# A change to a kernel

A Trainium2 kernel in Tile. Each change is traced through the code before it is run; then its result is given, and at the end why.

## The inputs

From the reference program:

~~~python
D_MODEL = 1024
BATCH = 1
SEQ = 256
DEPTH = 2
GRID_W = 64
CTX_LEN = 256
N_MOD = 6
EPS = 1e-6
N_BRANCH = 4
BRANCH_W = D_MODEL // N_BRANCH
FN_GROUPS = 4
FN_GW = BRANCH_W // FN_GROUPS
RW_HD = 64
RW_HEADS = BRANCH_W // RW_HD
RW_DECAY_RANK = 32
RW_ICL_RANK = 32
RW_GATE_RANK = 64
RW_COLS = 3 * BRANCH_W + RW_DECAY_RANK + RW_ICL_RANK + RW_GATE_RANK
RW_DECAY_SCALE = math.exp(-0.5)
RW_GN_EPS = 64e-5
DN_HD = 64
DN_HEADS = BRANCH_W // DN_HD
DN_CONV = 5
DN_CHUNK = 64
S5_GW = 16
S5_GROUPS = BRANCH_W // S5_GW
S5_STATE = 64
N_EXPERTS = 16
N_EXPERT_GROUPS = 4
EXPERTS_PER_GROUP = N_EXPERTS // N_EXPERT_GROUPS
TOP_K = 2
D_EXPERT = 256
IN_SIZES = (BRANCH_W, RW_COLS, 3 * BRANCH_W, BRANCH_W, 2 * DN_HEADS, 2 * DN_HEADS, BRANCH_W, N_BRANCH * D_MODEL)
N_IN = sum(IN_SIZES)
RW_SIZES = (BRANCH_W, BRANCH_W, BRANCH_W, RW_DECAY_RANK, RW_ICL_RANK, RW_GATE_RANK)
kernel_name = "hybrid_parallel_mixer_moe_trunk"
~~~

## The kernel

This version passes the check below. Parts that the changes do not touch are left out, as marked.

~~~python
import math
import numpy as np
import concourse.bass as bass
import concourse.tile as tile
from concourse import mybir
from concourse._compat import with_exitstack
F32 = mybir.dt.float32
F32R = mybir.dt.float32r
I32 = mybir.dt.int32
BF16 = mybir.dt.bfloat16
U32 = mybir.dt.uint32
AF = mybir.ActivationFunctionType
OP = mybir.AluOpType
AX = mybir.AxisListType
PSUM = bass.MemoryType.PSUM
D = 1024
T = 512
NJ = 8
HALF = 256
Q = 64
COL_FN, COL_RW, COL_QKV, COL_DG, COL_DA, COL_S5, COL_GATE = 0, 256, 1152, 1920, 2176, 2192, 2448
N_IN = 6544
DECAY = math.exp(-0.5)
EPS = 1e-6
GN_EPS = 64e-5
def host_consts():
    c = {}
    i = np.arange(128)
    c["ident"] = np.eye(128)
    c["blk64"] = (i[:, None] // 64 == i[None, :] // 64) * 1.0
    j = np.arange(64)
    strict0 = (j[:, None] < j[None, :]) * 1.0
    incl0 = (j[:, None] <= j[None, :]) * 1.0
    c["rwmask0"] = np.tile(np.concatenate([strict0, incl0], 1), (2, 1))
    c["rwmask1"] = np.tile(np.concatenate([strict0.T, incl0.T], 1), (2, 1))
# ... lines 36 to 52 left out
    dft = np.concatenate([dft[:128], dft[128:], c64, s64], 1).astype(np.float32)
    return big, dft, cols
PRM = [("rw_mu", 14), ("rw_w0", 4), ("rw_a0", 4), ("rw_k_k", 2), ("rw_k_a", 2), ("rw_r_k", 2),
       ("dn_conv", 30), ("s5_b_glu", 2), ("dn_norm_g", 1), ("s5_d", 2)]
PACK = PRM + [("c", 16), ("norm1_g", 8), ("norm2_g", 8), ("s5_lam", 32), ("s5_log_step", 16), ("dn_ab", 16),
              ("router_w", 128), ("router_b", 16)]
NPK = sum(n for _, n in PACK)
WIDE = [("w_ab", 128), ("rw_up", 512), ("s5_bc", 1024)]
TILES = list(range(COL_FN, COL_DA, 128)) + list(range(COL_S5, N_IN, 128))
def host_layout(a):
    a = {n: np.asarray(x) for n, x in a.items()}
    every = lambda v: np.broadcast_to(v.reshape(1, -1), (128, v.size))
    packs = []
    for L in range(2):
        p = {n: a[n][L].reshape(-1, 128).T for n, _ in PRM if n != "dn_norm_g"}
        p["dn_norm_g"] = np.concatenate([a["dn_norm_g"][L]] * 2)[:, None]
        p["c"] = np.concatenate([a["c"][0].reshape(128, 8), a["c_ctx"].reshape(128, 8)], 1)
        for n in ("norm1_g", "norm2_g"):
            p[n] = a[n][L].reshape(128, 8)
        p["s5_lam"] = np.concatenate([a[n][L].transpose(0, 2, 1).reshape(128, 16) for n in ("s5_lam_re", "s5_lam_im")], 1)
        p["s5_log_step"] = np.repeat(a["s5_log_step"][L], 64, 0)
        p["dn_ab"] = np.concatenate([every(a[n][L]) for n in ("dn_dt_bias", "dn_a_log")], 1)
        p["router_w"] = a["router_w"].reshape(128, 128)
        p["router_b"] = every(a["router_b"])
        p["w_ab"] = a["w_in"][L].reshape(128, 8, N_IN)[:, :, COL_DA:COL_DA + 16].reshape(128, 128)
        up = [a[n][L].transpose(1, 0, 2).reshape(32, 512) for n in ("rw_w_up", "rw_a_up")]
        g = a["rw_g_up"][L]
        p["rw_up"] = np.concatenate(up + [np.concatenate([g, np.zeros_like(g)], 1)], 0)
        b = [a[n][L].transpose(0, 2, 1, 3).reshape(128, 256) for n in ("s5_b_re", "s5_b_im")]
        c = [a[n][L].transpose(0, 3, 1, 2).reshape(128, 256) for n in ("s5_c_re", "s5_c_im")]
        p["s5_bc"] = np.concatenate(b + c, 1)
        for n, w in PACK + WIDE:
            assert p[n].shape == (128, w), n
        packs.append(np.concatenate([p[n] for n, _ in PACK + WIDE], 1))
    w = a["w_in"].reshape(2, 128, 8, N_IN)
    w = np.stack([w[..., c:c + 128].reshape(2, 128, 1024) for c in TILES], 1)
    w13 = np.stack([a["moe_w1"].reshape(2, 16, 128, 8, 256), a["moe_w3"].reshape(2, 16, 128, 8, 256)], 4)
    return {"prm": np.stack(packs), "w_tile": w, "moe_w13": w13.reshape(2, 16, 128, 4096)}
NFIX = 3520
SIZES = [n for n, m in zip((2048, 1024, 512), (2, 43, 3)) for _ in range(m)]
class K:
    pass
def make(tc, ctx, A):
    k = K()
    k.tc, k.nc, k.A = tc, tc.nc, A
    nc = k.nc
    k.cst = ctx.enter_context(tc.tile_pool(name="cst", bufs=1))
    k.wk = ctx.enter_context(tc.tile_pool(name="wk", bufs=1))
    k.ps = ctx.enter_context(tc.tile_pool(name="ps", bufs=1, space=PSUM))
    _, _, cols = host_consts()
    n = max(b for a, b in cols.values())
    k.fixed = k.cst.tile([128, NFIX], F32, name="fixed")
    k.used, k.kept, k.nrs, k.placed = 0, {}, 0, 0
    k.cbig = fix(k, n)
    nc.sync.dma_start(k.cbig, A["kc"])
    k.c = {m: k.cbig[:, a:b] for m, (a, b) in cols.items()}
    k.ident = k.c["ident"]
    k.cs64 = fix(k, 256)
    nc.scalar.dma_start(k.cs64, A["dft"][:, 1024:1280])
# ... lines 112 to 121 left out
def fix(k, n):
    k.used += n
    assert k.used <= NFIX
    return k.fixed[:, k.used - n:k.used]
def keep(k, name, shape, dt=F32):
    if name not in k.kept:
        n = math.prod(shape[1:])
        k.kept[name] = fix(k, n if dt != BF16 else (n + 1) // 2).bitcast(dt)
    t = k.kept[name]
    if len(shape) == 3:
        t = t.rearrange("p (a b) -> p a b", b=shape[2])
    elif len(shape) == 4:
        t = t.rearrange("p (a b c) -> p a b c", b=shape[2], c=shape[3])
    return t
PTAG = {"ss": "dd", "gemm": "gg", "gate": "gg", "ada": "gg"}
PCAP = {"rr": 2, "rY": 1, "dd": 3, "gg": 2}
def psum(k, tag):
    tag = PTAG.get(tag, tag)
    return k.ps.tile([128, 512], F32, tag=tag, name=tag, bufs=PCAP[tag])
def t4(k, shape, name, dt=F32):
    n = math.prod(shape[1:])
    o = PLAN[k.placed]
    k.placed += 1
    t = k.wk.tile([128, SIZES[o]], F32, tag="p%d" % o, name=name, bufs=1)[:shape[0], :n].bitcast(dt)
    if len(shape) > 2:
        names = "abcdef"[:len(shape) - 1]
        t = t.rearrange("p (%s) -> p %s" % (" ".join(names), " ".join(names)), **dict(zip(names[1:], shape[2:])))
    return t
def split(k, raw, name):
    hi, lo = [t4(k, list(raw.shape), name, F32R) for _ in range(2)]
    k.nc.scalar.copy(hi, raw)
    k.nc.vector.tensor_tensor(lo, raw, hi.bitcast(F32), op=OP.subtract)
    return hi, lo
def mm3(k, p, a, b, start, stop, **kw):
    for n, (x, y) in enumerate(((a[0], b[0]), (a[0], b[1]), (a[1], b[0]))):
        k.nc.tensor.matmul(p, lhsT=x, rhs=y, start=start and n == 0, stop=stop and n == 2, **kw)
def sub(w, *ix):
    return [x[ix] for x in w]
ALL = slice(None)
# ... lines 161 to 179 left out
def inverse(k, src, out, tag):
    nc = k.nc
    rows_dir = (0, 64)
    X = t4(k, [128, 32, 32], tag + "iA")
# ... lines 184 to 193 left out
    Y = t4(k, [128, 32, 32], tag + "iX")
# ... lines 195 to 204 left out
    XN, Z = tmp.rearrange("p (u j) -> p u j", j=32), X
# ... lines 206 to 237 left out
def load_cols(k, L, c0):
    raw = t4(k, [128, NJ, 128], "cw")
    k.nc.sync.dma_start(raw.rearrange("p j c -> p (j c)"), k.A["w_tile"][L, TILES.index(c0)])
    return split(k, raw, "cwh")
def gemm_cm(k, L, c0, lo=0, hi=T):
    w, p, lo0 = k.begun.pop(c0, None) or (load_cols(k, L, c0), psum(k, "gemm"), lo)
    gemm_part(k, p, w, lo0, hi)
    return p
def gemm_part(k, p, w, lo, hi):
    for j in range(NJ):
        mm3(k, p[:, lo:hi], sub(w, ALL, j), sub(k.hT[j], ALL, slice(lo, hi)), j == 0, j == NJ - 1, skip_group_check=lo > 0)
def gemm_begin(k, L, c0):
    w, p = load_cols(k, L, c0), psum(k, "gemm")
    gemm_part(k, p, w, 0, HALF)
    k.begun[c0] = w, p, HALF
def seg(ap, lo, hi):
    return ap[:, lo:hi].rearrange("p (s t) -> p s t", t=HALF)
def shift_evac(k, out, p, L, t, lo, hi):
    nc = k.nc
    mu = k.prms[L]
    c0, mp, mn = (mu["rw_c0"][:, t:t + 1], mu["rw_mp"][:, t:t + 1], mu["rw_mn"][:, t:t + 1])
    nc.scalar.activation(out[:, lo:hi], p[:, lo:hi], AF.Copy, scale=c0)
    o, i = seg(out, lo, hi), seg(p, lo, hi)
    nc.vector.scalar_tensor_tensor(o[:, :, 1:], i[:, :, :-1], mp, o[:, :, 1:], op0=OP.mult, op1=OP.add)
    nc.vector.scalar_tensor_tensor(o[:, :, :-1], i[:, :, 1:], mn, o[:, :, :-1], op0=OP.mult, op1=OP.add)
def wide(L, A, name):
    at = NPK
    for n, w in WIDE:
        if n == name:
            return A["prm"][L, :, at:at + w]
        at += w
def load_params(k, L):
    nc, A = k.nc, k.A
# ... lines 271 to 290 left out
def hp2(t):
    return t.rearrange("p a b -> p (a b)")
def rows(x):
    return slice(64 * x, 64 * x + 64)
def chunk(d, s):
    return s if d == 0 else (3 - s if s < 4 else 11 - s)
def f3(t):
    return t.rearrange("p t c q -> p (t c q)")
def v4(t):
    return t.rearrange("p t (c q) -> p t c q", q=Q)
def rwkv(k, L, want_ctx):
# ... lines 302 to 310 left out
    LW = lora[:, 0].rearrange("p (a b) -> p a b", a=2)
# ... lines 312 to 337 left out
    XE = [[[t4(k, [128, 4, 2, 128], "XE") for e in range(2)] for x in range(2)] for d in range(2)]
    KB = [[t4(k, [128, 4, 2, 2, Q], "KB") for e in range(2)] for x in range(2)]
    PQ = keep(k, "PQ", [128, 8, 4])
    yield
    c_r = 0 if want_ctx else 4
    for d in range(2):
        R = rows(d)
# ... lines 345 to 359 left out
        P = t4(k, [128, 2, 8, Q], "P")
# ... lines 361 to 373 left out
        for e in range(2):
            E = rows(e)
# ... lines 376 to 380 left out
            for x in range(2):
                C = slice(4 * x, 4 * x + 4)
# ... lines 383 to 397 left out
    for tt in range(r_lo // 128, 4):
# ... lines 399 to 403 left out
    VV = [t4(k, [128, 4, 256], "VV") for _ in range(2)]
# ... lines 405 to 417 left out
    AT = t4(k, [128, 8, 4, 64], "AT")
    GR = {x: t4(k, [128, 4, 4, 64], "GR") for x in range(c_r // 4, 2)}
    KBtm = [None, None]
    for d in range(2):
        R, O = rows(d), rows(1 - d)
# ... lines 423 to 451 left out
    Y = t4(k, [128, 4, 256], "rwY")
    S = None
    SU2 = t4(k, [128, 2, 2, 256], "SU")
    XS = t4(k, [128, 4, 256], "XS")
    def operand(s):
        u = SU2[:, s % 2]
        for d in range(2):
            nc.gpsimd.tensor_copy(u[rows(1 - d), d], VV[s // 4][rows(1 - d), chunk(d, s) % 4])
        return u
    SU = operand(0)
    for d in range(2):
        nc.gpsimd.memset(SU[rows(d), d], 0.0)
    for s in range(8):
        pX = psum(k, "rr")
        for d in range(2):
            c, R = chunk(d, s), rows(d)
            for h in range(4):
                nc.tensor.matmul(pX[R, h * 64:h * 64 + 64], lhsT=XE[d][c // 4][h % 2][:, c % 4, h // 2, 0:64],
                                 rhs=SU[:, d, h * 64:h * 64 + 64], start=True, stop=True, tile_position=(0, 64 * d))
        xs = XS[:, s % 2]
        nc.vector.tensor_copy(xs, pX[:, :256])
        post = chunk(0, s) >= c_r
        if post:
# ... lines 475 to 482 left out
        for d in range(2):
            c, R = chunk(d, s), rows(d)
            for h in range(4):
                nc.tensor.matmul(pS[R, h * 64:h * 64 + 64], lhsT=AT[R, c, h],
                                 rhs=xs[R, h * 64:h * 64 + 64], start=True, stop=True, tile_position=(64 * d, 64 * d))
            (nc.scalar.copy if d else nc.vector.tensor_copy)(SU[R, d], pS[R, :256])
        if s < 7:
            pN = psum(k, "rr")
# ... lines 491 to 504 left out
            S = sn
            for d in range(2):
                (nc.vector.tensor_copy if d else nc.scalar.copy)(nxt[rows(d), d], hp2(S)[rows(d)])
        if post:
            for d in range(2):
# ... lines 510 to 514 left out
                H = rows(c % 2)
                if s % 4 < 2:
                    nc.scalar.copy(Y[H, c // 2], pY[H, :256])
                else:
                    nc.vector.tensor_tensor(Y[H, c // 2], Y[H, c // 2], pY[H, :256], op=OP.add)
        SU = nxt
# ... lines 521 to 531 left out
    for sg in range(0 if want_ctx else 1, 2):
# ... lines 533 to 536 left out
        def bc(ap):
            return ap[:, :, None].to_broadcast([128, 8, 64])
# ... lines 539 to 548 left out
        for cc in range(2):
            v = slice(cc * 64, cc * 64 + 64)
            vv = VV[sg][v, cc:cc + 3:2].rearrange("p a (h v) -> p a h v", v=64)
            nc.vector.tensor_tensor(yq[v].rearrange("p (a h) v -> p a h v", a=2), vv,
# ... lines 553 to 555 left out
        for tt in range(2):
            for t in range(2):
                nc.tensor.transpose(pT[:, t * 256 + tt * 128:t * 256 + tt * 128 + 128],
                                    y2[:, tt, t * 128:t * 128 + 128], k.ident)
        lo = sg * HALF
        nc.vector.tensor_tensor(yT[:, :, lo:lo + HALF], pT.rearrange("p (t c) -> p t c", t=2), gT[:, :, lo:lo + HALF],
# ... lines 562 to 564 left out
def deltanet(k, L, want_ctx):
# ... lines 566 to 568 left out
    KK = [t4(k, [128, 8, 2, Q], "KK") for _ in range(2)]
    for x in (1, 2, 0):
# ... lines 571 to 590 left out
            vT = u
            continue
        if x == 0:
            QT = t4(k, [128, 2, 8, Q], "QT")
        nc.scalar.activation(th[:, :, lo:], u[:, :, lo:], AF.Square, scale=0.5)
        for t in range(2):
            p = psum(k, "dd")
            nc.tensor.matmul(p[:, lo:], lhsT=k.c["blk64"], rhs=th[:, t, lo:], start=True, stop=True)
            nc.scalar.activation(th[:, t, lo:], p[:, lo:], AF.Ln, bias=k.eps[:, 0:1])
        nc.scalar.activation(th[:, :, lo:], th[:, :, lo:], AF.Exp, scale=-0.5)
        c0 = lo // 64
        for t in range(2):
            nc.vector.scalar_tensor_tensor(KK[t][:, c0:, 1] if x == 1 else QT[:, t, c0:], v4(u)[:, t, c0:],
                                           0.5 if x == 1 else 0.0625, v4(th)[:, t, c0:], op0=OP.mult, op1=OP.mult)
        if x == 1:
            for t in range(2):
                nc.gpsimd.tensor_copy(KK[t][:, :, 0], KK[t][:, :, 1])
        yield
    w = t4(k, [128, NJ, 16], "wab")
    nc.scalar.dma_start(w.rearrange("p j c -> p (j c)"), wide(L, k.A, "w_ab"))
    w = split(k, w, "wabh")
    pa = psum(k, "dd")
    for t in range(4):
        for j in range(NJ):
            mm3(k, pa[:, t * 16:t * 16 + 16], sub(k.hT[j], slice(None), slice(t * 128, t * 128 + 128)), sub(w, slice(None), j),
                j == 0, j == NJ - 1)
    dtb = prm["dn_ab"].rearrange("p (a b) -> p a b", a=2)
    la = keep(k, "la", [128, 4, 8])
    be = keep(k, "be", [128, 4, 8])
    e0 = keep(k, "dn_e", [128, 4, 8])
    pav = pa[:, :64].rearrange("p (t c) -> p t c", c=16)
    nc.scalar.activation(dtb[:, 1], dtb[:, 1], AF.Exp)
    nc.vector.tensor_tensor(la, pav[:, :, 0:8], dtb[:, 0:1].to_broadcast([128, 4, 8]), op=OP.add)
    nc.scalar.activation(e0, la, AF.Abs)
    nc.scalar.activation(e0, e0, AF.Exp, scale=-1.0)
    nc.scalar.activation(e0, e0, AF.Ln, bias=k.eps[:, 2:3])
    nc.vector.scalar_tensor_tensor(la, la, 0.0, e0, op0=OP.max, op1=OP.add)
    nc.vector.scalar_tensor_tensor(la, la, -1.0, dtb[:, 1:2].to_broadcast([128, 4, 8]), op0=OP.mult, op1=OP.mult)
    nc.scalar.activation(be, pav[:, :, 8:16], AF.Tanh, scale=0.5)
    nc.vector.tensor_scalar(be, be, 0.5, 0.5, op0=OP.mult, op1=OP.add)
    pg = psum(k, "dd")
    pgv = pg[:, :96].rearrange("p (x t a h) -> p x t a h", x=3, a=2, h=4)
    for d in range(2):
        R, O = rows(d), rows(1 - d)
        for par in range(2):
            cs = slice(par * 64, par * 64 + 64)
            lad = la[:, :, d * 4:d * 4 + 4]
            nc.tensor.matmul(pgv[R, 0, :, par], lhsT=k.c["tri%dblk" % d][:, cs], rhs=lad, start=True, stop=True,
                             tile_position=(0, 64 * d))
            nc.tensor.matmul(pgv[R, 1, :, par], lhsT=k.ident[:, cs], rhs=be[:, :, d * 4:d * 4 + 4], start=True,
                             stop=True, tile_position=(0, 64 * d))
            nc.tensor.matmul(pgv[O, 2, :, par], lhsT=k.c["blk64"][:, cs], rhs=lad, start=True, stop=True,
                             tile_position=(0, 64 - 64 * d))
    gc = keep(k, "gc", [128, 6, 32])
    nc.vector.tensor_copy(gc[:, 0:3], pg[:, :96].rearrange("p (x u) -> p x u", x=3))
    pt = psum(k, "dd")
    ptv = pt[:, :32].rearrange("p (t a h) -> p t a h", a=2, h=4)
    for d in range(2):
# ... lines 649 to 651 left out
    G, BT, EGT, NEG, EKT, NBT = range(6)
# ... lines 653 to 658 left out
    for d in range(2):
        O = rows(1 - d)
        for s0 in (0, 4):
# ... lines 662 to 664 left out
            nc.scalar.activation(o, gc[O, EGT].rearrange("p (c h) -> p c h", h=4)[:, s0:s0 + 4], AF.Exp)
    def bc(col, n=32, sl=slice(None)):
        return gc[:, col][:, sl, None].to_broadcast([128, n, 64])
    yield
    E = [t4(k, [128, 16, 64], "E") for _ in range(2)]
    for c2 in range(4):
        p = psum(k, "dd")
        for cc in range(2):
            for h in range(4):
                for d in range(2):
                    o = (cc * 4 + h) * 64
                    nc.tensor.matmul(p[rows(d), o:o + 64],
                                     lhsT=la[:, c2, d * 4 + h:d * 4 + h + 1].to_broadcast([128, 64]),
                                     rhs=k.c["tri%dblk" % d][:, cc * 64:cc * 64 + 64], start=True, stop=True,
                                     tile_position=(0, 64 * d))
        sl = slice(c2 * 8, c2 * 8 + 8)
        nc.vector.tensor_tensor(E[c2 // 2][:, c2 % 2 * 8:c2 % 2 * 8 + 8], p.rearrange("p (u i) -> p u i", i=64), bc(G, 8, sl), op=OP.subtract)
    for e in E:
# ... lines 683 to 686 left out
    def E4(c2):
        return E[c2 // 2].rearrange("p (c h) i -> p c h i", h=4)[:, c2 % 2 * 2:c2 % 2 * 2 + 2]
    def products(c0, rhs, out):
        for c2 in range(c0 // 2, 4):
            for e in range(2):
                p = psum(k, "dd")
                pv = p[:, :256].rearrange("p (c t n) -> p c t n", c=2, t=2)
                for cc in range(2):
                    for t in range(2):
                        c = 2 * c2 + cc
                        nc.tensor.matmul(pv[:, cc, t], lhsT=KK[t][rows(e), c].rearrange("p s q -> p (s q)"),
                                         rhs=rhs[t][rows(e), c], start=True, stop=True, tile_position=(64 * e, 0))
                out(c2, slice(e, None, 2), pv)
    yield
    AT = t4(k, [128, 8, 4, 64], "AT")
    products(0, [x[:, :, 1] for x in KK], lambda c2, hs, pv: nc.vector.tensor_tensor(AT[:, 2 * c2:2 * c2 + 2, hs], pv, E4(c2)[:, :, hs], op=OP.mult))
    ATu = AT.rearrange("p c h i -> p (c h) i")
    nc.gpsimd.tensor_tensor(ATu, ATu, bc(NBT), op=OP.mult)
    yield
    at = lambda d, a, b: ATu[a:b]
    yield from inverse(k, at, at, "dd")
    yield
    AQ = [{x: t4(k, [128, 4, 4, 64], "AQ") for x in range(c_r // 4, 2)} for _ in range(2)]
    def attn(c2, hs, pv):
        for d in range(2):
            R = rows(d)
            nc.vector.tensor_tensor(AQ[d][c2 // 2][R, c2 % 2 * 2:c2 % 2 * 2 + 2, hs], pv[R], E4(c2)[R, :, hs], op=OP.mult)
    products(c_r, [QT[:, t] for t in range(2)], attn)
    for d in range(2):
        eg = t4(k, [128, 2, 8, Q], "eg")
        for t in range(2):
            p = psum(k, "dd")
            for tt in range(c_r // 2, 4):
                for e in range(2):
# ... lines 721 to 725 left out
        for e in range(2):
            Er, O = rows(e), rows(1 - d)
            for x in AQ[d]:
                C = slice(4 * x, 4 * x + 4)
# ... lines 730 to 732 left out
    KT = [t4(k, [128, 16, 64], "KT") for _ in range(2)]
    KG = [t4(k, [128, 16, 64], "KG") for _ in range(2)]
    VV = [t4(k, [128, 4, 256], "dVV") for _ in range(2)]
    for c2 in range(4):
        hf, hs = c2 // 2, slice(c2 % 2 * 8, c2 % 2 * 8 + 8)
        for x in range(2):
            p = psum(k, "dd")
            for cc in range(2):
                c = 2 * c2 + cc
# ... lines 742 to 749 left out
                for t in range(2):
                    nc.tensor.transpose(p[:, cc * 256 + t * 128:cc * 256 + t * 128 + 128],
                                        vd[t].rearrange("p a q -> p (a q)"), k.ident)
            if x == 0:
                sl = slice(c2 * 8, c2 * 8 + 8)
# ... lines 755 to 760 left out
    WT = [[t4(k, [128, 16, 64], "WT") for _ in range(2)] for _ in range(2)]
    for d in range(2):
        R = rows(d)
        for x in range(2):
            (nc.gpsimd.tensor_copy if d else nc.scalar.copy)(hp2(WT[d][x])[R], hp2(ATu)[R, x * 1024:x * 1024 + 1024])
    for g in range(4):
        p = psum(k, "dd")
        for u in range(8):
            for d in range(2):
                R = rows(d)
                nc.tensor.matmul(p[rows(1 - d), u * 64:u * 64 + 64], lhsT=KG[g // 2][R, g % 2 * 8 + u], rhs=ATu[R, g * 8 + u],
                                 start=True, stop=True, tile_position=(64 * d, 64 - 64 * d))
        for d in range(2):
            O = rows(1 - d)
            (nc.vector.tensor_copy if d else nc.scalar.copy)(hp2(WT[d][g // 2])[O, g % 2 * 512:g % 2 * 512 + 512], p[O])
    yield
    Y = t4(k, [128, 4, 256], "dnY")
    S = None
    VS2 = t4(k, [128, 2, 2, 256], "VS")
    DS = t4(k, [128, 2, 256], "dS")
    def operand(s):
        u = VS2[:, s % 2]
        for d in range(2):
            nc.gpsimd.tensor_copy(u[rows(d), d], VV[s // 4][rows(d), chunk(d, s) % 4])
        return u
    VS = operand(0)
    for d in range(2):
        nc.gpsimd.memset(VS[rows(1 - d), d], 0.0)
    for s in range(8):
# ... lines 790 to 800 left out
        if s < 7:
# ... lines 802 to 815 left out
            S = sn
            for d in range(2):
                O = rows(1 - d)
                (nc.vector.tensor_copy if d else nc.scalar.copy)(nxt[O, d], hp2(S)[O])
        if chunk(0, s) >= c_r:
            pY = psum(k, "dd")
            for d in range(2):
                c = chunk(d, s)
                H = rows(c % 2)
# ... lines 825 to 831 left out
        VS = nxt
# ... lines 833 to 848 left out
        for tt in range(2):
# ... lines 850 to 870 left out
TWO_PI = 2 * math.pi
CW1 = 6.28125
CW2 = TWO_PI - CW1
MAGIC = 1.5 * 2.0 ** 23
S5C = 8
NCH = T // S5C
def cmul(eng, o, a, b, t):
    eng.tensor_tensor(o[0], a[0], b[0], op=OP.mult)
    eng.tensor_tensor(t, a[1], b[1], op=OP.mult)
    eng.tensor_tensor(o[0], o[0], t, op=OP.subtract)
    eng.tensor_tensor(o[1], a[0], b[1], op=OP.mult)
    eng.tensor_tensor(t, a[1], b[0], op=OP.mult)
    eng.tensor_tensor(o[1], o[1], t, op=OP.add)
def s5_setup(k, L):
    nc, A, prm = k.nc, k.A, k.prms[L]
# ... lines 886 to 892 left out
    def tt(a, b, c, op):
        v.tensor_tensor(sm[:, a], sm[:, b], sm[:, c], op=op)
    def ts(a, b, s1, s2, op0, op1):
        v.tensor_scalar(sm[:, a], sm[:, b], s1, s2, op0=op0, op1=op1)
# ... lines 897 to 942 left out
    C = [C[:, 0], C[:, 1]]
# ... lines 944 to 951 left out
    def tab(which, m, r, hf, eng):
        g = slice(8 * hf, 8 * hf + 8)
        t = t4(k, [128, 8, 8, 16], "s5t")
        a = [po[:, which, x, :, g].rearrange("p i g -> p g i")[:, :, :, None].to_broadcast([128, 8, 8, 16])
             for x in range(2)]
        b = [m[x][:, g, None, :].to_broadcast([128, 8, 8, 16]) for x in range(2)]
        cmul(eng, r, a, b, t)
    o.W = [[t4(k, [128, 8, 128], "s5W") for _ in range(2)] for x in range(2)]
    V = [[t4(k, [128, 8, 8, 16], "s5V") for _ in range(2)] for x in range(2)]
# ... lines 961 to 984 left out
    for r in range(4):
        pa = psum(k, "ss")
# ... lines 987 to 989 left out
        for q in range(4):
            g = r * 4 + q
            M = slice(32 * q, 32 * q + 16)
# ... lines 993 to 1010 left out
    o.T = [t4(k, [128, 8, 128], "s5T") for _ in range(2)]
# ... lines 1012 to 1016 left out
    E = [t4(k, [128, 16, 64], "s5E") for _ in range(2)]
# ... lines 1018 to 1020 left out
    def square(a, b):
        v.tensor_tensor(tmp[:, 0], a[:, 1], a[:, 1], op=OP.mult)
        v.tensor_scalar(b[:, 0], tmp[:, 0], -2.0, 1.0, op0=OP.mult, op1=OP.add)
        v.scalar_tensor_tensor(b[:, 1], a[:, 0], 2.0, a[:, 1], op0=OP.mult, op1=OP.mult)
# ... lines 1025 to 1042 left out
def s5(k, L, o, want_ctx):
    nc, A, prm = k.nc, k.A, k.prms[L]
# ... lines 1045 to 1052 left out
    U = t4(k, [128, 16, 64], "s5U")
# ... lines 1054 to 1086 left out
    S = [t4(k, [128, 16, 64], "s5S") for _ in range(2)]
# ... lines 1088 to 1139 left out
def fnet(k, L, want_ctx):
    nc, A = k.nc, k.A
# ... lines 1142 to 1145 left out
    for t in range(2):
        p = gemm_cm(k, L, COL_FN + t * 128, lo)
        nc.scalar.copy(uT[:, t, lo:], p[:, lo:])
        yield
    yT = t4(k, [128, 2, T], "ya")
    for sg in range(lo // HALF, 2):
        v = t4(k, [128, 2, 2, 256], "fna")
        for tt in range(2):
            tk = sg * HALF + tt * 128
            p = psum(k, "ss")
            for t in range(2):
                nc.tensor.matmul(p[:, t * 256:t * 256 + 256], lhsT=uT[:, t, tk:tk + 128], rhs=k.cs64, start=True, stop=True)
            (nc.scalar.copy if tt else nc.vector.tensor_copy)(v[:, tt].rearrange("p t n -> p (t n)"), p)
        p = psum(k, "ss")
        for t in range(2):
            for tt in range(2):
                for x in range(2):
                    nc.tensor.matmul(p[:, t * 256:t * 256 + 256], lhsT=v[:, tt, t, x * 128:x * 128 + 128],
                                     rhs=dft[:, tt, x * 256:x * 256 + 256], start=(tt + x == 0), stop=(tt + x == 2))
        nc.scalar.copy(yT[:, :, sg * HALF:sg * HALF + HALF], p.rearrange("p (t n) -> p t n", t=2))
        yield
    k.y[0] = yT
NEXP = 16
BIG = 1.0e30
BEG = (0, 1)
SEQ = (
# ... lines 1172 to 1177 left out
PLAN = [
# ... lines 1179 to 1224 left out
def cond_silu(k):
    nc, A = k.nc, k.A
    raw = k.prms[0]["c"].rearrange("p (s j) -> p s j", s=2)
    th = keep(k, "cth", [128, 2, NJ])
    nc.scalar.activation(th, raw, AF.Tanh, scale=0.5)
    nc.vector.scalar_tensor_tensor(th, th, 1.0, raw, op0=OP.add, op1=OP.mult)
    k.cs = fix(k, NJ * 32).rearrange("p (j s n) -> p j s n", s=2, n=16)
    nc.vector.tensor_scalar(k.cs, th.rearrange("p s j -> p j s")[:, :, :, None].to_broadcast([128, NJ, 2, 16]), 0.5, None,
                            op0=OP.mult)
def adaln(k, L, md, rounds):
    nc, A = k.nc, k.A
    wv = A["w_mod"][L].rearrange("(p j) c -> p j c", j=NJ)
    for r in rounds:
        c0 = r * 2 * D
        bm = t4(k, [128, 512], "abm")
        b = A["b_mod"][L, c0:c0 + 2 * D].rearrange("(m h n) -> h m n", m=2, h=2)
        for h in range(2):
            nc.scalar.dma_start(bm[rows(h)], b[h][:, None, :].to_broadcast([2, 32, 512]))
        p = psum(k, "ada")
        for j in range(NJ):
# ... lines 1245 to 1256 left out
            if j == 3:
                yield
        nc.vector.tensor_tensor(bm, bm, p, op=OP.add)
        if r == 0:
            norm1_cols(k, L, bm)
        else:
            if r == 2:
                g = t4(k, [128, 512], "abg")
                for h in range(2):
                    R = slice(64 * h, 64 * h + 32)
                    nc.scalar.dma_start(g[R], A["norm2_g"][L, h * 512:h * 512 + 512][None, :].to_broadcast([32, 512]))
                    nc.vector.scalar_tensor_tensor(bm[R], bm[R], 1.0, g[R], op0=OP.add, op1=OP.mult)
            for s in range(2):
                for h in range(2):
                    nc.scalar.dma_start(md[s, c0:c0 + 2 * D].rearrange("(m h n) -> h m n", m=2, h=2)[h],
                                        bm[64 * h + 16 * s:64 * h + 64:32])
        yield
def norm1_cols(k, L, bm):
    nc = k.nc
    g = k.prms[L]["norm1_g"]
    p = psum(k, "ada")
    for j in range(NJ):
        for h in range(2):
            R = rows(h)
            nc.tensor.matmul(p[R, j * 4:j * 4 + 4], lhsT=bm[R, j::NJ], rhs=k.ident[R, 64 * h:64 * h + 64:16], start=True,
                             stop=True, tile_position=(64 * h, 64 * h))
    pv = p[:, 0:4 * NJ].rearrange("p (j m s) -> p m s j", m=2, s=2)
    m = keep(k, "mod1%d" % L, [128, 2, 2, NJ])
    nc.vector.scalar_tensor_tensor(m[:, 1], pv[:, 1], 1.0, g[:, None, :].to_broadcast([128, 2, NJ]), op0=OP.add, op1=OP.mult)
    nc.vector.tensor_copy(m[:, 0], pv[:, 0])
    k.mod1[L] = m[:, 1], m[:, 0]
def rstd_of(k, x, junk=None):
    nc = k.nc
    xs = x if isinstance(x, list) else [x]
    k.nrs = (k.nrs + 1) % 4
    st = keep(k, "rs%d" % k.nrs, [128, 2])
    for n, x in enumerate(xs):
        if junk is None:
            junk = t4(k, [128, D], "sqj")
        nc.scalar.activation(junk, x, AF.Square, accum_out=st[:, n:n + 1])
    return rsqrt(k, st[:, :len(xs)], 1.0 / D, EPS, "rsq%d_%d" % (len(xs), k.nrs))
def norm1(k, xs, s, sc, sh):
    nc = k.nc
    lo = 0 if s == 1 else HALF
    diag = t4(k, [128, 2, 128], "diag")
    r, c = rstd_of(k, xs)
    for n in range(2):
        nc.vector.tensor_scalar(diag[:, n], k.ident, r[:, n:n + 1], c, op0=OP.mult, op1=OP.mult)
    for j2 in range(4):
        p = psum(k, "dd")
        raws = t4(k, [128, 2, HALF], "hraw")
        for jj in range(2):
            for tt in range(2):
                o = jj * 256 + tt * 128
                nc.tensor.matmul(p[:, o:o + 128], lhsT=xs[tt][:, j2 * 2 + jj::NJ], rhs=diag[:, tt], start=True, stop=True)
        for jj in range(2):
            j = j2 * 2 + jj
            hi, lw = sub(k.hT[j], slice(None), slice(lo, lo + HALF))
            i = p[:, jj * 256:jj * 256 + 256]
            raw = raws[:, jj]
            nc.scalar.activation(hi, i, AF.Identity, scale=sc[:, s, j:j + 1], bias=sh[:, s, j:j + 1])
            nc.vector.tensor_scalar(raw, i, sc[:, s, j:j + 1], sh[:, s, j:j + 1], op0=OP.mult, op1=OP.add)
            (nc.gpsimd if j % 2 else nc.vector).tensor_tensor(lw, raw, hi.bitcast(F32), op=OP.subtract)
ORDER = (3, 0, 1, 2)
def gates(k, L, lo, thd):
    nc = k.nc
    for i in ORDER:
        for n in range(8):
            p = gemm_cm(k, L, COL_GATE + i * D + n * 128, lo)
            if n % 2 == 0:
                th = t4(k, [128, 2, T - lo], "gth")
            nc.scalar.activation(th[:, n % 2], p[:, lo:], AF.Tanh, scale=0.5)
            if n % 2:
                nc.sync.dma_start(thd[i, n - 1:n + 1].rearrange("n p c -> p n c"), th)
            k.ng += 1
            yield
def merge(k, L, lo, thd):
    nc, A = k.nc, k.A
    N = T - lo
    per = 1024 // N
    for i in ORDER:
        y = split(k, k.y[i][:, :, lo:], "yh")
        for n in range(8):
            if n % 4 == 0:
                wb = t4(k, [128, 2, 512], "cw")
                nc.sync.dma_start(wb, A["w_branch"][L, i].rearrange("(t p) c -> p t c", p=128)[:, :, n * 128:n * 128 + 512])
                wb = split(k, wb, "cwh")
            if n % per == 0:
                th = t4(k, [128, per, N], "th")
# ... lines 1346 to 1350 left out
            for t in range(2):
                mm3(k, p[:, :N], sub(wb, ALL, t, slice(n % 4 * 128, n % 4 * 128 + 128)), sub(y, ALL, t), t == 0, t == 1)
            nc.vector.scalar_tensor_tensor(acc if i == ORDER[0] else t_, t_, 1.0, p[:, :N], op0=OP.add, op1=OP.mult)
            if i != ORDER[0]:
# ... lines 1355 to 1358 left out
def bcast_row(k, row, name):
    t = t4(k, [128, D], name)
    k.nc.scalar.dma_start(t, row[None, :].to_broadcast([128, D]))
    return t
def load_out(k, L):
    for n in range(8):
        w = t4(k, [128, D], "wout")
        k.nc.sync.dma_start(w, k.A["w_out"][L, n * 128:n * 128 + 128])
        k.wout.append(w)
        if n % 2:
            yield
def project_out(k, L, lo, xsrc, md, tiles, xs):
    nc, A = k.nc, k.A
    N = T - lo
    per = 1024 // N
    mT = [split(k, m, "mTh") for m in k.mT]
    for _ in k.wload:
        pass
    m2, wo = {}, [split(k, w, "wouth") for w in k.wout]
    for tt in tiles:
        s = 1 if tt < 2 else 0
        if s not in m2:
            m2[s] = bcast_row(k, md[s, 2 * D:3 * D], "m2")
        xs[tt] = t4(k, [128, D], "x")
        nc.scalar.dma_start(xs[tt], xsrc[tt])
    for x, tt in enumerate(tiles):
        tmp = t4(k, [128, D], "gtmp")
        for hf in range(2):
            cs = slice(hf * 512, hf * 512 + 512)
            p = psum(k, "gemm")
            tk = slice(x * 128, x * 128 + 128)
            for n in range(8):
                mm3(k, p, sub(mT[n // per], ALL, n % per, tk), sub(wo[n], ALL, cs), n == 0, n == 7)
            nc.vector.scalar_tensor_tensor(tmp[:, cs], p, 0.5, m2[1 if tt < 2 else 0][:, cs], op0=OP.mult, op1=OP.mult)
            nc.gpsimd.tensor_tensor(xs[tt][:, cs], xs[tt][:, cs], tmp[:, cs], op=OP.add)
        yield
def expert_weights(k, L, e):
    A, w13, w2 = k.A, [], []
    for x in range(4):
        w = t4(k, [128, 2, 512], "w13")
        k.nc.sync.dma_start(w.rearrange("p j f -> p (j f)"), A["moe_w13"][L, e, :, x * 1024:x * 1024 + 1024])
        w13 += [w[:, 0], w[:, 1]]
    for t in range(2):
        w2.append(t4(k, [128, D], "w2"))
        k.nc.sync.dma_start(w2[t], A["moe_w2"][L, e, t * 128:t * 128 + 128])
    return w13, w2
def preload(k, L):
    for e in range(NEXP):
        k.pre[e] = expert_weights(k, L, e)
        yield
def expert_in(k, xg, xT=None):
    nc = k.nc
    if xT is None:
        xT = t4(k, [128, NJ, 128], "xgT")
    for j4 in range(2):
        p = psum(k, "dd")
        for j in range(4):
            nc.tensor.transpose(p[:, j * 128:j * 128 + 128], xg[:, j4 * 4 + j::NJ], k.ident)
        (nc.scalar.copy if j4 else nc.vector.tensor_copy)(xT[:, j4 * 4:j4 * 4 + 4].rearrange("p j t -> p (j t)"), p)
    return [xT[:, j] for j in range(NJ)]
def expert_up(k, xT, w13s, C):
    nc = k.nc
    ph = psum(k, "rr")
    for j in range(NJ):
        for i, w13 in enumerate(w13s):
            M = slice(i * C, i * C + C)
            nc.tensor.matmul(ph[M], lhsT=xT[j][:, M], rhs=w13[j], start=(j == 0), stop=(j == NJ - 1),
                             tile_position=(0, i * C), skip_group_check=True)
    act = t4(k, [128, 2, 256], "act")
    aT = act[:, 1]
    act = act[:, 0]
    nc.scalar.activation(act, ph[:, :256], AF.Tanh, scale=0.5)
    nc.vector.scalar_tensor_tensor(act, act, 1.0, ph[:, :256], op0=OP.add, op1=OP.mult)
    nc.vector.tensor_tensor(act, act, ph[:, 256:], op=OP.mult)
    return act, aT.rearrange("p (t c) -> p t c", t=2)
def expert_down(k, act, w2s, C, yo=None, m5=None):
    nc = k.nc
    act, aT = act
    pa = psum(k, "dd")
    for t in range(2):
        nc.tensor.transpose(pa[:, t * 128:t * 128 + 128], act[:, t * 128:t * 128 + 128], k.ident)
    nc.scalar.copy(aT.rearrange("p t c -> p (t c)"), pa[:, :256])
    if yo is None:
        yo = t4(k, [128, D], "yo")
    for hf in range(2):
        cs = slice(hf * 512, hf * 512 + 512)
        p = psum(k, "gemm")
        for t in range(2):
            for i, w2 in enumerate(w2s):
                M = slice(i * C, i * C + C)
# ... lines 1449 to 1452 left out
        else:
            (nc.scalar.copy if hf else nc.vector.tensor_copy)(yo[:, cs], p)
    return yo
def moe(k, L, proj, xs, md, tiles, C, cap):
    nc, A, tc = k.nc, k.A, k.tc
    next(proj)
    NT = len(tiles)
# ... lines 1460 to 1462 left out
    per = 128 // C
    few = NT == 2
    h2d = None if few else tc.dram_tile([NT * 128, D], F32, name="h2d%d" % L)
    hs, ohs = [], []
    ybd = tc.dram_tile([nslot, D], F32, name="ybd%d" % L)
    rw = k.prms[0]["router_w"].rearrange("p (j e) -> p j e", j=NJ)
    rb = k.prms[0]["router_b"]
    pl = psum(k, "rY")
    pr = psum(k, "dd")
    pt = psum(k, "rr")
    v = nc.vector
    rt = t4(k, [128, 1024], "rt")
    R = rt[:, 0:768].rearrange("p (x t e) -> p x t e", x=12, t=4)
# ... lines 1476 to 1494 left out
    def tt_(o, x, y, op):
        v.tensor_tensor(o, x, y, op=op)
    def views(n):
        ns = slice(n, n + 1)
        return (ns, lambda x: R[:, x, ns], lambda x: mt[:, x, ns],
                lambda x, m: g1[:, x, ns, None].to_broadcast([128, 1, m]),
                pr[:, n * 16:n * 16 + 16].rearrange("p (t e) -> p t e", e=16))
# ... lines 1502 to 1504 left out
        def first_max(val, order, x, scratch):
            v.tensor_reduce(g1[:, x, ns], val, axis=AX.X, op=OP.max)
            v.scalar_tensor_tensor(scratch, val, best(x), order, op0=OP.is_equal, op1=OP.mult)
            v.tensor_reduce(g1[:, x, ns], scratch, axis=AX.X, op=OP.max)
# ... lines 1509 to 1568 left out
            tt_(a(o), a(oh), bcol(w, NEXP), OP.mult)
        tt_(a(EQ), a(EQ), a(SEL), OP.add)
        tt_(a(TM), a(TM), a(EQ), OP.mult)
    bc = {}
    for n, tt in enumerate(tiles):
        s = 1 if tt < 2 else 0
        if s not in bc:
            bc[s] = (bcast_row(k, md[s, 4 * D:5 * D], "sc2"), bcast_row(k, md[s, 3 * D:4 * D], "sh2"))
        h, hT = t4(k, [128, D], "h2"), t4(k, [128, NJ, 128], "h2T")
        nc.gpsimd.tensor_tensor(h, xs[tt], bc[s][0], op=OP.mult)
        r, c = rstd_of(k, xs[tt], hT.rearrange("p j t -> p (j t)"))
        v.tensor_scalar(r, r, c, None, op0=OP.mult)
        v.scalar_tensor_tensor(h, h, r, bc[s][1], op0=OP.mult, op1=OP.add)
        if not few:
            nc.gpsimd.dma_start(h2d[n * 128:n * 128 + 128], h)
        for j4 in range(2):
            p = psum(k, "dd")
            for j in range(4):
                nc.tensor.transpose(p[:, j * 128:j * 128 + 128], h[:, j4 * 4 + j::NJ], k.ident)
            (nc.scalar.copy if j4 else v.tensor_copy)(hT[:, j4 * 4:j4 * 4 + 4].rearrange("p j t -> p (j t)"), p)
        for j in range(NJ):
            nc.tensor.matmul(pl[:, n * 16:n * 16 + 16], lhsT=hT[:, j], rhs=rw[:, j], start=(j == 0), stop=(j == NJ - 1))
        if few:
            hs.append(split(k, h, "h2h"))
        if n + 1 < NT:
            next(proj)
        route(n)
    if few:
        m5s = bcast_row(k, md[0, 5 * D:6 * D], "m5")
    else:
        lst = keep(k, "lst", [128, 2, NEXP])
        v.tensor_reduce(lst[:, 0:2, :nblk], pt[:, :NT * nblk * 2].rearrange("p (n b x) -> p x b n", x=2, b=nblk),
                        axis=AX.X, op=OP.add)
        idx = keep(k, "idx", [128, NEXP], I32)
        v.scalar_tensor_tensor(idx[:, :nblk], lst[:, 1, :nblk], 128.0, lst[:, 0, :nblk], op0=OP.mult, op1=OP.add)
    for n in range(NT):
        weigh(n)
# ... lines 1606 to 1610 left out
    yield
    def up(bl, xT):
        w13s, w2s = [], []
        for e in range(bl * per, bl * per + per):
            w13, w2 = k.pre.pop(e, None) or expert_weights(k, L, e)
            w13s.append(w13)
            w2s.append(w2)
        return expert_up(k, xT, w13s, C), w2s
    xts = []
    def rows_in(bl):
        if few:
            if bl % 2 == 0:
                xts.append([t4(k, [128, 4, 256], "xgT") for _ in range(2)])
                for j2 in range(0, NJ, 2):
                    p = psum(k, "dd")
                    for j in range(2):
                        for n in range(NT):
                            for x in range(2):
                                nc.tensor.matmul(p[:, j * 256:j * 256 + 256], lhsT=hs[n][x][:, j2 + j::NJ],
                                                 rhs=ohs[n][:, bl * 128:bl * 128 + 256], start=(n + x == 0),
                                                 stop=(n + x == NT))
                    o = xts[-1][j2 // 4][:, j2 % 4:j2 % 4 + 2]
                    (nc.scalar.copy if j2 % 4 else v.tensor_copy)(o.rearrange("p j t -> p (j t)"), p)
            return [x[:, j, bl % 2 * 128:bl % 2 * 128 + 128] for x in xts[-1] for j in range(4)]
        xg = t4(k, [128, D], "xg")
        nc.gpsimd.indirect_dma_start(out=xg, out_offset=None, in_=h2d,
                                     in_offset=bass.IndirectOffsetOnAxis(ap=idx[:, bl:bl + 1], axis=0))
        return expert_in(k, xg)
    def down(bl, act, w2s):
        yo = expert_down(k, act, w2s, C, None, m5s if few else None)
        nc.scalar.dma_start(ybd[bl * 128:bl * 128 + 128], yo)
    prev, xT = None, rows_in(0)
    dw = None
    for bl in range(nblk):
        cur = up(bl, xT)
        if bl + 1 < nblk:
            xT = rows_in(bl + 1)
# ... lines 1648 to 1650 left out
        if not few and bl == 4:
            dw = t4(k, [128, 4, 2, 128], "dw")
            for n in range(NT):
                for x in range(2):
                    nc.scalar.activation(dw[:, n, x], k.ident, AF.Copy, scale=wk[:, 2 + x, n:n + 1])
        yield
    down(nblk - 1, *prev)
    yield
    most = nc.values_load(cnt[0:1, 0:1], min_val=0, max_val=NT * 128)
    with tc.If(most > cap):
# ... lines 1661 to 1663 left out
        with tc.For_i(0, NEXP, 1) as e:
            w13 = [t4(k, [128, 1024], "w13") for _ in range(4)]
            for x in range(4):
                nc.sync.dma_start(w13[x], A["moe_w13"][L, bass.ds(e, 1), :, x * 1024:x * 1024 + 1024].rearrange("e p f -> p (e f)"))
            w13 = [w[:, x:x + 512] for w in w13 for x in (0, 512)]
            w2 = [t4(k, [128, D], "w2") for _ in range(2)]
            for t in range(2):
                nc.sync.dma_start(w2[t], A["moe_w2"][L, bass.ds(e, 1), t * 128:t * 128 + 128].rearrange("e p c -> p (e c)"))
            xg, xT, yo = t4(k, [128, D], "xg"), t4(k, [128, NJ, 128], "xgT"), t4(k, [128, D], "yo")
            for n, tt in enumerate(tiles):
                if few:
                    tt_(xg, hs[n][0].bitcast(F32), hs[n][1].bitcast(F32), OP.add)
                else:
                    nc.sync.dma_start(xg, h2d[n * 128:n * 128 + 128])
                expert_down(k, expert_up(k, expert_in(k, xg, xT), [w13], 128), [w2], 128, yo)
                nc.scalar.activation(yo, yo, AF.Copy, scale=R[:, TM, n, bass.ds(e, 1)])
                tt_(yo, yo, m5[1 if tt < 2 else 0], OP.mult)
                v.scalar_tensor_tensor(xs[tt], yo, 0.5, xs[tt], op0=OP.mult, op1=OP.add)
    m5 = {}
    for n, tt in enumerate(tiles):
# ... lines 1684 to 1692 left out
        if few:
            for x in range(2):
                v.scalar_tensor_tensor(xs[tt], ga[x], wk[:, 2 + x, n:n + 1], xs[tt], op0=OP.mult, op1=OP.add)
            yield
            continue
        for hf in range(2):
            cs = slice(hf * 512, hf * 512 + 512)
            p = psum(k, "dd")
            for x in range(2):
                nc.tensor.matmul(p, lhsT=dw[:, n, x], rhs=ga[x][:, cs], start=(x == 0), stop=(x == 1))
            v.tensor_tensor(ga[0][:, cs], p, m5[s][:, cs], op=OP.mult)
            nc.gpsimd.tensor_tensor(xs[tt][:, cs], xs[tt][:, cs], ga[0][:, cs], op=OP.add)
        yield
@with_exitstack
def tile_trunk(ctx, tc, A, out):
# ... lines 1708 to 1716 left out
    md = [tc.dram_tile([2, 6 * D], F32, name="md%d" % L) for L in range(2)]
    xs = {tt: t4(k, [128, D], "x0") for tt in range(4)}
    k.begun = {}
    k.mod1, k.late = {}, {x: [(src[tt], xs[tt]) for tt in r] for x, r in ((4, (0, 1)), (5, (2, 3)))}
    ada = {"A": adaln(k, 0, md[0], range(3)), "a": adaln(k, 1, md[1], range(3))}
    for _ in range(2):
        next(ada["A"])
    load_params(k, 1)
    for L in range(2):
# ... lines 1726 to 1735 left out
        for c in SEQ[L]:
            if c == "n":
                sc, sh = k.mod1[L]
                hT = [[t4(k, [128, 2, T], n, F32R) for n in ("hT", "hTl")] for _ in range(4)]
                k.hT = [sub(hT[j // 2], ALL, j % 2) for j in range(NJ)]
                for s in (1, 0):
                    pair = [2 - 2 * s, 3 - 2 * s]
                    if L:
                        for _ in range(4 if s else 0):
                            next(ffn)
                        for tt in pair:
                            nc.sync.dma_start(src[tt], xs[tt])
                    norm1(k, [xs[tt] for tt in pair], s, sc, sh)
                    if s:
                        c = next(c for c in SEQ[L][SEQ[L].index("n") + 1:] if c != "s")
# ... lines 1751 to 1763 left out
        tiles = [0, 1, 2, 3] if want else [2, 3]
# ... lines 1765 to 1767 left out
        xs = {}
# ... lines 1769 to 1785 left out
    for n, tt in enumerate((2, 3)):
        r, c = rstd_of(k, xs[tt])
        nc.vector.tensor_scalar(r, r, c, None, op0=OP.mult)
        nc.vector.scalar_tensor_tensor(xs[tt], xs[tt], r, fg, op0=OP.mult, op1=OP.mult)
        nc.sync.dma_start(out[0, n * 128:n * 128 + 128], xs[tt])
_INS = [
    "x", "ctx", "w_mod", "b_mod", "norm2_g", "rw_ln_g", "rw_ln_b", "s5_w_glu", "w_branch", "w_out", "moe_w2", "final_g",
]
def kernel(**inputs):
# ... lines 1795 to 1800 left out
    def put(name, a):
        a = np.ascontiguousarray(a)
        arrays[f"in_{name}_dram"] = a
        args[name] = nc.dram_tensor(f"in_{name}_dram", a.shape, _mybir.dt.from_np(a.dtype), kind="ExternalInput").ap()
# ... lines 1805 to 1811 left out
    out = nc.dram_tensor("out_0_dram", (1, 256, 1024), _mybir.dt.float32, kind="ExternalOutput").ap()
# ... lines 1813 to 1817 left out
~~~

## The check

Each version is built for the chip and then run in the instruction-level simulator with its race detector on. The run must end, and the outputs must be finite and agree with the reference within bounds. A version can fail by a data race, a semaphore race, a deadlock, NaN or inf, wrong values, a read of memory that it has not written, or a refusal by the build. The simulator fills memory that was never written with NaN and refuses most reads of bytes that still belong to an earlier tile. Tile gives a tile its slot at its first write; tiles of one tag take their slots in the order in which the code first writes them, while other ready work may be reordered; a deadlock over slots is found when the kernel is built. The race detector takes semaphore waits and drains, with what follows from them, as order. Queue order serves between TensorE's matmuls and transposes, except in the row-tile case below; on another engine it does not order a compute instruction's write after an earlier compute instruction's read, whatever the distance. It also counts as data races, when nothing orders them, two engines on one PSUM bank and 32-partition quadrant, reads included; two matmuls from different row tiles of one tiling mode into one bank and quadrant; and two Pool instructions in which different Q7 cores both read or both write the same 16 partitions, the cores being counted from each operand's start partition. A wait on an engine's compute instruction covers its earlier compute instructions. Most reads of SBUF or PSUM bytes last written under another tensor's name are refused, padding included.

## Change 1, to the kernel above

~~~diff
--- before.py
+++ after.py
@@ -68,13 +68,13 @@
         p["dn_norm_g"] = np.concatenate([a["dn_norm_g"][L]] * 2)[:, None]
         p["c"] = np.concatenate([a["c"][0].reshape(128, 8), a["c_ctx"].reshape(128, 8)], 1)
         for n in ("norm1_g", "norm2_g"):
-            p[n] = a[n][L].reshape(128, 8)
+            p[n] = a[n][L].reshape(8, 128).T
         p["s5_lam"] = np.concatenate([a[n][L].transpose(0, 2, 1).reshape(128, 16) for n in ("s5_lam_re", "s5_lam_im")], 1)
         p["s5_log_step"] = np.repeat(a["s5_log_step"][L], 64, 0)
         p["dn_ab"] = np.concatenate([every(a[n][L]) for n in ("dn_dt_bias", "dn_a_log")], 1)
-        p["router_w"] = a["router_w"].reshape(128, 128)
+        p["router_w"] = a["router_w"].reshape(8, 128, 16).transpose(1, 0, 2).reshape(128, 128)
         p["router_b"] = every(a["router_b"])
-        p["w_ab"] = a["w_in"][L].reshape(128, 8, N_IN)[:, :, COL_DA:COL_DA + 16].reshape(128, 128)
+        p["w_ab"] = a["w_in"][L].reshape(8, 128, N_IN)[:, :, COL_DA:COL_DA + 16].transpose(1, 0, 2).reshape(128, 128)
         up = [a[n][L].transpose(1, 0, 2).reshape(32, 512) for n in ("rw_w_up", "rw_a_up")]
         g = a["rw_g_up"][L]
         p["rw_up"] = np.concatenate(up + [np.concatenate([g, np.zeros_like(g)], 1)], 0)
@@ -84,9 +84,9 @@
         for n, w in PACK + WIDE:
             assert p[n].shape == (128, w), n
         packs.append(np.concatenate([p[n] for n, _ in PACK + WIDE], 1))
-    w = a["w_in"].reshape(2, 128, 8, N_IN)
+    w = a["w_in"].reshape(2, 8, 128, N_IN).transpose(0, 2, 1, 3)
     w = np.stack([w[..., c:c + 128].reshape(2, 128, 1024) for c in TILES], 1)
-    w13 = np.stack([a["moe_w1"].reshape(2, 16, 128, 8, 256), a["moe_w3"].reshape(2, 16, 128, 8, 256)], 4)
+    w13 = np.stack([a[n].reshape(2, 16, 8, 128, 256).transpose(0, 1, 3, 2, 4) for n in ("moe_w1", "moe_w3")], 4)
     return {"prm": np.stack(packs), "w_tile": w, "moe_w13": w13.reshape(2, 16, 128, 4096)}
 NFIX = 3520
 SIZES = [n for n, m in zip((2048, 1024, 512), (2, 43, 3)) for _ in range(m)]
@@ -606,14 +606,16 @@
             for t in range(2):
                 nc.gpsimd.tensor_copy(KK[t][:, :, 0], KK[t][:, :, 1])
         yield
-    w = t4(k, [128, NJ, 16], "wab")
-    nc.scalar.dma_start(w.rearrange("p j c -> p (j c)"), wide(L, k.A, "w_ab"))
-    w = split(k, w, "wabh")
+    wab = t4(k, [128, T], "wab")
+    nc.scalar.dma_start(wab[:, :NJ * 16], wide(L, k.A, "w_ab"))
+    w = [x.rearrange("p (j c) -> p j c", c=16) for x in split(k, wab[:, :NJ * 16], "wabh")]
+    pa, abT = psum(k, "dd"), wab[0:16]
+    for j in range(NJ):
+        mm3(k, pa[0:16], sub(w, ALL, j), k.hT[j], j == 0, j == NJ - 1)
+    nc.scalar.copy(abT, pa[0:16])
     pa = psum(k, "dd")
     for t in range(4):
-        for j in range(NJ):
-            mm3(k, pa[:, t * 16:t * 16 + 16], sub(k.hT[j], slice(None), slice(t * 128, t * 128 + 128)), sub(w, slice(None), j),
-                j == 0, j == NJ - 1)
+        nc.tensor.transpose(pa[:, t * 16:t * 16 + 16], abT[:, t * 128:t * 128 + 128], k.ident[0:16, 0:16])
     dtb = prm["dn_ab"].rearrange("p (a b) -> p a b", a=2)
     la = keep(k, "la", [128, 4, 8])
     be = keep(k, "be", [128, 4, 8])
@@ -1276,10 +1278,10 @@
     g = k.prms[L]["norm1_g"]
     p = psum(k, "ada")
     for j in range(NJ):
-        for h in range(2):
-            R = rows(h)
-            nc.tensor.matmul(p[R, j * 4:j * 4 + 4], lhsT=bm[R, j::NJ], rhs=k.ident[R, 64 * h:64 * h + 64:16], start=True,
-                             stop=True, tile_position=(64 * h, 64 * h))
+        h = j // 4
+        R = rows(h)
+        nc.tensor.matmul(p[:, j * 4:j * 4 + 4], lhsT=bm[R, j % 4 * 128:j % 4 * 128 + 128],
+                         rhs=k.ident[R, 64 * h:64 * h + 64:16], start=True, stop=True, tile_position=(64 * h, 0))
     pv = p[:, 0:4 * NJ].rearrange("p (j m s) -> p m s j", m=2, s=2)
     m = keep(k, "mod1%d" % L, [128, 2, 2, NJ])
     nc.vector.scalar_tensor_tensor(m[:, 1], pv[:, 1], 1.0, g[:, None, :].to_broadcast([128, 2, NJ]), op0=OP.add, op1=OP.mult)
@@ -1308,7 +1310,7 @@
         for jj in range(2):
             for tt in range(2):
                 o = jj * 256 + tt * 128
-                nc.tensor.matmul(p[:, o:o + 128], lhsT=xs[tt][:, j2 * 2 + jj::NJ], rhs=diag[:, tt], start=True, stop=True)
+                nc.tensor.matmul(p[:, o:o + 128], lhsT=xs[tt][:, (j2 * 2 + jj) * 128:(j2 * 2 + jj) * 128 + 128], rhs=diag[:, tt], start=True, stop=True)
         for jj in range(2):
             j = j2 * 2 + jj
             hi, lw = sub(k.hT[j], slice(None), slice(lo, lo + HALF))
@@ -1413,7 +1415,7 @@
     for j4 in range(2):
         p = psum(k, "dd")
         for j in range(4):
-            nc.tensor.transpose(p[:, j * 128:j * 128 + 128], xg[:, j4 * 4 + j::NJ], k.ident)
+            nc.tensor.transpose(p[:, j * 128:j * 128 + 128], xg[:, (j4 * 4 + j) * 128:(j4 * 4 + j) * 128 + 128], k.ident)
         (nc.scalar.copy if j4 else nc.vector.tensor_copy)(xT[:, j4 * 4:j4 * 4 + 4].rearrange("p j t -> p (j t)"), p)
     return [xT[:, j] for j in range(NJ)]
 def expert_up(k, xT, w13s, C):
@@ -1584,7 +1586,7 @@
         for j4 in range(2):
             p = psum(k, "dd")
             for j in range(4):
-                nc.tensor.transpose(p[:, j * 128:j * 128 + 128], h[:, j4 * 4 + j::NJ], k.ident)
+                nc.tensor.transpose(p[:, j * 128:j * 128 + 128], h[:, (j4 * 4 + j) * 128:(j4 * 4 + j) * 128 + 128], k.ident)
             (nc.scalar.copy if j4 else v.tensor_copy)(hT[:, j4 * 4:j4 * 4 + 4].rearrange("p j t -> p (j t)"), p)
         for j in range(NJ):
             nc.tensor.matmul(pl[:, n * 16:n * 16 + 16], lhsT=hT[:, j], rhs=rw[:, j], start=(j == 0), stop=(j == NJ - 1))
@@ -1626,7 +1628,7 @@
                     for j in range(2):
                         for n in range(NT):
                             for x in range(2):
-                                nc.tensor.matmul(p[:, j * 256:j * 256 + 256], lhsT=hs[n][x][:, j2 + j::NJ],
+                                nc.tensor.matmul(p[:, j * 256:j * 256 + 256], lhsT=hs[n][x][:, (j2 + j) * 128:(j2 + j) * 128 + 128],
                                                  rhs=ohs[n][:, bl * 128:bl * 128 + 256], start=(n + x == 0),
                                                  stop=(n + x == NT))
                     o = xts[-1][j2 // 4][:, j2 % 4:j2 % 4 + 2]
~~~

### Trace

1. The diff, hunk by hunk.
- Hunk 1, `host_layout`: `norm1_g`, `norm2_g`, `router_w`, `w_ab` move from feature `8*p + j` to feature `128*j + p`. `p["c"]` is unchanged.
- Hunk 2: `w_tile` and `moe_w13` get the same new feature order.
- Hunk 3, `deltanet`: `wab` becomes a `[128, T]` tile; the a/b product goes to `pa[0:16]` over 512 columns, is copied to `abT = wab[0:16]` and transposed into a second `"dd"` tile.
- Hunk 4, `norm1_cols`: one matmul per `j`, output `p[:, j*4:j*4+4]`, `tile_position=(64*h, 0)` with `h = j // 4`, PSUM tag `"ada"` mapped to `"gg"`.
- Hunks 5 to 8, `norm1`, `expert_in`, `moe` (router transpose), `rows_in`: strided slices `j::NJ` become contiguous blocks of 128 columns.

2. Do host and chip agree on the layout? `reshape(8, 128).T[p, j]` is element `128*j + p`. `w[L, p, j, c]` is `w_in[L, 128*j + p, c]`. For `moe_w13`, each array becomes `(2, 16, 128, 8, 256)`, stacked at axis 4 into 4096 columns, as before. `router_w` gives `[p, j*16 + e]`, read as `"p (j e) -> p j e"`. On the chip, `norm1` with `j2 = 0, jj = 1` takes columns 128:256 and with `j2 = 3, jj = 1` columns 896:1024, so `hT[j][p]` holds feature `128*j + p`. `expert_in`, the router transpose and `rows_in` run `j` from 0 to 7 over the same blocks. The conditioning pair keeps its old order on both sides: `p["c"]` and `wv = ...rearrange("(p j) c -> p j c", j=NJ)`. `norm2_g` is read in `adaln` from `A["norm2_g"]`, not from the pack. `load_params` is partly left out. The printed contractions match.

3. Hunk 3, the slot plan. `t4` reads `PLAN[k.placed]` once per call. Before: one `t4` plus two in `split`; after: the same three, so later indices do not shift. `wab` now needs 512 floats per partition, and the smallest entry of `SIZES` is 512, so it fits any slot. It lives until the transposes rather than until the split. The readers that release it wait on `k.hT`, `w` and two `"dd"` tiles (`PCAP` 3). `PLAN` and `SEQ` are left out, so the next tenant of that slot is unseen.

4. Hunk 3, operands. `split` on `wab[:, :128]` yields `[128, 128]` float32r `hi` and `lo`, viewed as `[128, 8, 16]`. `mm3` uses `lhsT` of `[128, 16]` and `rhs = k.hT[j][x]` of `[128, 512]`; the output is 16 partitions by 512 fp32, 2 KiB, one bank. `start` is set only for `j == 0, n == 0`, and 24 matmuls form one group. Both halves of `hT` are written by `norm1` (`s` = 1 and 0); the old code read all 512 tokens as well. The builder's rules for a float32r output of 16 partitions are not printed.

5. Hunk 3, writes before reads. `nc.scalar.copy(abT, pa[0:16])` overwrites `wab[0:16, 0:512]`, of which columns 0:128 were read by `split` on ScalarE and VectorE. The copy waits on the last matmul; those matmuls wait on `hi` and `lo`, so both raw reads are complete first. The transposes read `abT[:, 0:128]` up to `abT[:, 384:512]`, all written by that copy under the name `wab`. Outputs land in columns 0:16, 16:32, 32:48, 48:64, partition = token, which is what `pav = pa[:, :64]` expects. All four start at partition 0 with 16 rows, one row tile. This hunk is sound on the printed lines.

6. Hunk 4, values. `bm` is loaded as `"(m h n) -> h m n"` into `bm[rows(h)]`, so partitions 0:64 hold features 0:512 and partitions 64:128 features 512:1024. Trip `j = 0`: `h = 0`, columns 0:128, features 0 to 127. Trip `j = 3`: columns 384:512, features 384 to 511. Trip `j = 4`: `h = 1`, columns 0:128 of the upper half, features 512 to 639. Trip `j = 7`: features 896 to 1023. In each case this is `128*j + p`. `rhs` picks local rows 0, 16, 32, 48, the `(m s)` order of `pv`. `lhsT` is 64 by 128, output 128 partitions starting at 0, row position equal to the operands' start partition. The arithmetic is right.

7. Hunk 4, row tiles and the bank. Old code: `p[R, j*4:j*4+4]` with `tile_position=(64*h, 64*h)`. Row tile 0 wrote partitions 0:64 (quadrants 0, 1), and row tile 64 wrote partitions 64:128 (quadrants 2, 3), so the two never met in a quadrant. New code, by trip:
- `j = 0..3`: position (0, 0), partitions 0:128, columns 0:16 of `p`.
- `j = 4..7`: position (64, 0), partitions 0:128, columns 16:32 of `p`.
`p = psum(k, "ada")` is one `[128, 512]` fp32 tile, one bank. All eight matmuls have 64 rows and 128 columns, one tiling mode. Trips 3 and 4 therefore come from different row tiles and write the same bank in all four quadrants.

8. Does anything order trip 4 after trip 3? Both are `nc.tensor.matmul` with nothing between them. Their inputs, `bm` (written by `nc.vector.tensor_tensor(bm, bm, p, op=OP.add)`) and `k.ident`, are complete before trip 0, and no producer of them depends on trips 0 to 3. The columns 12:16 and 16:20 are disjoint, so no data dependency links them. Tile gives two TensorE instructions into one bank queue order only, and the check states that queue order does not serve across row tiles. The Trainium skill, "PSUM — Partial Sum Buffer", states that different row tiles may not access one bank at the same time, that software has to synchronize them, and that a different address in the same bank and quadrant still collides. The first VectorE read of `pv` waits on the matmuls but comes after the pair. The pair is unordered: a PSUM conflict of the kind the detector counts.

9. Neighbouring new matmuls. In `norm1`, `expert_in`, `moe` and `rows_in` the operands span 128 partitions from 0, a single row tile, and only the free-dimension slice changes. `products` alternates `tile_position=(64 * e, 0)` with a fresh `psum(k, "dd")` for each `e`, a separate tile per row tile, which `norm1_cols` now lacks.

10. Weighing. `norm1_cols` is called at `r == 0` of `adaln`; the printed yields put it in the second `next(ada["A"])`, ahead of the layer loop, so it precedes `deltanet` and `moe`, whose `hT` depends on `k.mod1`. The row-tile conflict of steps 7 and 8 stands on every schedule, since no semaphore separates trips 0 to 3 from trips 4 to 7. A build refusal or slot deadlock from hunk 3 would come earlier, but rests on unseen lines only and ranks as possible. Values are consistent. The forecast is a data race, reported between the matmuls of `j <= 3` and `j = 4` into the `"gg"` bank in `norm1_cols` for layer 0.

Verdict before the run: it fails with a data race (chance of passing: 6 in 100).

### Result

The version failed with a data race.

~~~text
PsumBankConflict: PSUM bank conflict (core 0): PE WRITE(gg_166) and the earlier PE WRITE(gg_166) both use PSUM bank 1, partitions 0-31, and nothing orders them: the earlier instruction is PE instruction #48 and engine PE is only synchronized with PE instructions through #44. PSUM collision: two Tensor Engine matmuls from different row tiles (stationary operands at SBUF partitions 0 and 64, tiling mode 64x128) write the same PSUM bank quadrant (partitions 0-127 and 0-127) without ordering. The PE array runs different row tiles of one tiling mode concurrently; on trn2 this is NRT error 1004 (PSUM_COLLISION) at 4 or more fp32 columns per matmul and silently wrong sums at 1-2 columns.
Prior Instruction I-170 :  PE Matmult out=[dt.float32@gg_166_set+12:[[512, 128], [1, 4]]] in=[dt.float32@fixed_64_set:[[3520, 64], [16, 4]], dt.float32@abm_93_set+384:[[512, 64], [1, 128]]] start_tensor_calc=True stop_tensor_calc=True tile_size=(64, 128) tile_position=(0, 0) 
Current Instruction I-171 :  PE Matmult out=[dt.float32@gg_166_set+16:[[512, 128], [1, 4]]] in=[dt.float32@fixed_64_set+225344:[[3520, 64], [16, 4]], dt.float32@abm_93_set+32768:[[512, 64], [1, 128]]] start_tensor_calc=True stop_tensor_calc=True tile_size=(64, 128) tile_position=(64, 0) 
~~~

## Trying a fix

Steps 7 and 8 found it: I-170 (`j = 3`, position (0, 0), `gg_166+12`) and I-171 (`j = 4`, position (64, 0), `gg_166+16`) share bank 1 unordered. The repair must put all eight `norm1_cols` matmuls on one row tile.

~~~diff
--- before.py
+++ after.py
@@ -1280,7 +1280,6 @@
     for j in range(NJ):
         h = j // 4
-        R = rows(h)
-        nc.tensor.matmul(p[:, j * 4:j * 4 + 4], lhsT=bm[R, j % 4 * 128:j % 4 * 128 + 128],
-                         rhs=k.ident[R, 64 * h:64 * h + 64:16], start=True, stop=True, tile_position=(64 * h, 0))
+        nc.tensor.matmul(p[:, j * 4:j * 4 + 4], lhsT=bm[:, j % 4 * 128:j % 4 * 128 + 128],
+                         rhs=k.ident[:, 64 * h:64 * h + 64:16], start=True, stop=True)
     pv = p[:, 0:4 * NJ].rearrange("p (j m s) -> p m s j", m=2, s=2)
     m = keep(k, "mod1%d" % L, [128, 2, 2, NJ])
~~~

All eight matmuls now contract 128 partitions from 0, so queue order serves. The chosen `k.ident` columns are zero in the other half, hence the values stay. `bm` is filled on all 128 partitions by its two loads and the add, so no NaN should enter. No tile or PSUM count changes. The remaining risk is hunk 3: its 16-partition float32r product and the longer life of `wab` in an unseen slot plan, neither reached by the failed run. Chance of passing: 85 in 100.

The patched version passed the check.

The run confirms the cure: with one row tile, queue order serves, and the zero rows of `k.ident` keep the values. One row tile is not the only repair, as "must" above has it: a PSUM tile of its own for each row position, or a wait between trips 3 and 4, would also keep the two apart (neither was run). A build refusal or a slot deadlock from hunk 3 was no longer a risk either, since the failing version had already been built; what was left open was how hunk 3 runs. The patch gives up the 64-row tiles of `norm1_cols`, and with them a possible overlap of the two halves. Hunk 3 passed only together with the rest, so no run proves it alone; the patched version was not run on a chip. The printed lines show no other place to mend.

## Why change 1 failed

Different row tiles of one tiling mode must not write one bank and quadrant at once, and software has to order them: so the message and the Trainium skill, "PSUM — Partial Sum Buffer". Before the change, `p[R, ...]` with `(64 * h, 64 * h)` kept the two row tiles in different quadrants. A chip is exposed too: at 4 fp32 columns per matmul both sources give error 1004 where the writes overlap (not run).

The trace in hindsight. Steps 7 and 8 decided it and hold. Step 3 rested on the left-out `PLAN` and `SEQ`, and step 4 on unprinted builder rules for a 16-partition float32r output. The failing version was built, and the patched version keeps the `deltanet` change, so in the simulator there is no refusal, slot deadlock or value out of bounds there. Step 2's doubt over the partly left-out `load_params` is settled the same way. The trace named no second fault, and the patched version showed none.

To carry over. When a change widens a row-tiled matmul's output to more partitions or alters `tile_position`, list per trip the row position, PSUM tile and quadrants written. Two row positions of one tiling mode that share a bank and quadrant collide unless ordered, even on disjoint columns.
